# A change to a kernel

A Trainium2 kernel in raw Bass for eight cores. Each change is traced through the code before it is run; then its result is given, and at the end why.

## The inputs

From the reference program:

~~~python
D_MODEL = 1024
BATCH = 16
SEQ = 2048
DEPTH = 1
DEC_BATCH = 8
DEC_SEQ = 32
PAST_LEN = 1024
CHUNK = 64
PLE_DIM = 256
EPS = 1e-6
NEG_INF = -1e30
N_HEADS_A = 16
HEAD_DIM_A = 64
ATT_WIDTH = N_HEADS_A * HEAD_DIM_A
LEFT_CHUNKS = 8
ATT_PAST = LEFT_CHUNKS * CHUNK
BAND = ATT_PAST + CHUNK
REL_CLIP = 128
SSM_EXPAND = 2
D_INNER = SSM_EXPAND * D_MODEL
SSM_HEAD_DIM = 64
N_HEADS_S = D_INNER // SSM_HEAD_DIM
N_GROUPS = 4
HEADS_PER_GROUP = N_HEADS_S // N_GROUPS
D_STATE = 128
SSM_CONV = 4
CONV_DIM = D_INNER + 2 * N_GROUPS * D_STATE
D_FF = 3 * D_MODEL
FFN_CONV = 3
IN_SIZES = (ATT_WIDTH, ATT_WIDTH, ATT_WIDTH, D_INNER, CONV_DIM, N_HEADS_S, 2 * D_MODEL)
N_IN = 3 * ATT_WIDTH + D_INNER + CONV_DIM + N_HEADS_S + 2 * D_MODEL
def setup_inputs(seed: int = 0) -> dict:
    key = jax.random.key(seed)
    ks = jax.random.split(key, 40)
    f32 = jnp.float32
    def nrm(k, shape, s):
        return s * jax.random.normal(k, shape, f32)
    l_att = min(ATT_PAST, PAST_LEN)
    dt0 = jnp.exp(jax.random.uniform(ks[20], (DEPTH, N_HEADS_S), f32, math.log(1e-3), math.log(1e-1)))
    dt_bias = dt0 + jnp.log(-jnp.expm1(-dt0))
    a_log = jnp.log(jax.random.uniform(ks[21], (DEPTH, N_HEADS_S), f32, 1.0, 16.0))
    return {
        'x_prompt': nrm(ks[0], (BATCH, SEQ, D_MODEL), 1.0),
        'x_sample': nrm(ks[1], (DEC_BATCH, DEC_SEQ, D_MODEL), 1.0),
        'cache_k': nrm(ks[2], (DEPTH, DEC_BATCH, l_att, N_HEADS_A, HEAD_DIM_A), 1.0),
        'cache_v': nrm(ks[3], (DEPTH, DEC_BATCH, l_att, N_HEADS_A, HEAD_DIM_A), 1.0),
        'state_ssm': nrm(ks[4], (DEPTH, DEC_BATCH, N_HEADS_S, SSM_HEAD_DIM, D_STATE), 0.1),
        'state_conv_ssm': nrm(ks[5], (DEPTH, DEC_BATCH, SSM_CONV - 1, CONV_DIM), 1.0),
        'state_conv_ffn': nrm(ks[6], (DEPTH, DEC_BATCH, FFN_CONV - 1, 2 * D_FF), 1.0),
        'p_prompt': nrm(ks[7], (DEPTH, BATCH, SEQ, PLE_DIM), 1.0),
        'p_sample': nrm(ks[8], (DEPTH, DEC_BATCH, DEC_SEQ, PLE_DIM), 1.0),
        'g_mix': 1.0 + nrm(ks[9], (DEPTH, D_MODEL), 0.05),
        'w_in': nrm(ks[10], (DEPTH, D_MODEL, N_IN), D_MODEL ** -0.5),
        'b_gate': nrm(ks[11], (DEPTH, 2 * D_MODEL), 0.01),
        'g_q': 1.0 + nrm(ks[12], (DEPTH, HEAD_DIM_A), 0.05),
        'g_k': 1.0 + nrm(ks[13], (DEPTH, HEAD_DIM_A), 0.05),
        'rel_bias': nrm(ks[14], (DEPTH, N_HEADS_A, 2 * REL_CLIP + 1), 0.1),
        'conv_ssm_w': nrm(ks[15], (DEPTH, SSM_CONV, CONV_DIM), SSM_CONV ** -0.5),
        'conv_ssm_b': nrm(ks[16], (DEPTH, CONV_DIM), 0.01),
        'dt_bias': dt_bias,
        'a_log': a_log,
        'd_skip': 1.0 + nrm(ks[17], (DEPTH, N_HEADS_S), 0.1),
        'g_ssm': 1.0 + nrm(ks[18], (DEPTH, D_INNER), 0.05),
        'w_proj_a': nrm(ks[19], (DEPTH, ATT_WIDTH, D_MODEL), ATT_WIDTH ** -0.5),
        'w_proj_b': nrm(ks[22], (DEPTH, D_INNER, D_MODEL), D_INNER ** -0.5),
        'w_out': nrm(ks[23], (DEPTH, D_MODEL, D_MODEL), D_MODEL ** -0.5),
        'g_ffn': 1.0 + nrm(ks[24], (DEPTH, D_MODEL), 0.05),
        'w_up': nrm(ks[25], (DEPTH, D_MODEL, 2 * D_FF), D_MODEL ** -0.5),
        'ffn_conv_w': nrm(ks[26], (DEPTH, FFN_CONV, 2 * D_FF), FFN_CONV ** -0.5),
        'ffn_conv_b': nrm(ks[27], (DEPTH, 2 * D_FF), 0.01),
        'w_down': nrm(ks[28], (DEPTH, D_FF, D_MODEL), D_FF ** -0.5),
        'g_ple': 1.0 + nrm(ks[29], (DEPTH, D_MODEL), 0.05),
        'w_ple_gate': nrm(ks[30], (DEPTH, D_MODEL, D_MODEL), D_MODEL ** -0.5),
        'w_ple': nrm(ks[31], (DEPTH, PLE_DIM, D_MODEL), PLE_DIM ** -0.5),
    }
~~~

## The kernel

This version passes the check below. Parts that the changes do not touch are left out, as marked.

~~~python
import numpy as np
from contextlib import ExitStack
import concourse.bass as bass
import concourse.mybir as mybir
from concourse.bass_utils import run_bass_kernel_spmd
F32 = mybir.dt.float32
BF16 = mybir.dt.bfloat16
AF = mybir.ActivationFunctionType
ALU = mybir.AluOpType
AX = mybir.AxisListType
EPS = 1e-6
D = 1024
# ... lines 13 to 16 left out
for _name, _w in [('gmix', 8), ('gffn', 8), ('gple', 8), ('gq', 1), ('gk', 1), ('bgate', 16), ('cw', 96), ('cb', 24),
                  ('fw', 144), ('fb', 48), ('dtb', 32), ('alog', 32), ('dskip', 16), ('gssm', 16), ('ch', 16)]:
# ... lines 19 to 24 left out
    def at(self, t, u=0, back=0):
        return self.handle, self.step * max(0, t * self.per + u + 1 - back)
    def inc(self, t, u=0):
        assert self.count == t * self.per + u, (self.handle, self.count, t, u)
        self.count += 1
        return self.handle, self.step
class Tile:
    def __init__(self, t, kind, s, ti, NT):
        self.t, self.s, self.ti = t, s, ti
        self.sample = kind == 's'
        self.bs = 32 if self.sample else 128
        self.nb = 1 if self.sample else 4
        self.ncol = self.bs * self.nb
        self.first = self.sample or ti == 0
        self.last = self.sample or ti == NT - 1
        self.t0 = 0 if self.sample else ti * 512
# ... lines 41 to 45 left out
        else:
            groups = []
            for kbs in ([(-1,), (0,), (-4, 1), (-3, 2), (-2, 3)] if ti else [(0,), (1, 3), (2,)]):
                c, g = 0, []
                for kb in kbs:
                    q0, q1 = max(kb, 0), min(kb + 4, 3)
                    g.append((self.cur if kb >= 0 else 1 - self.cur, kb % 4, 128, q0, q1 - q0 + 1, c, kb - q0 + 4))
                    c += 128 * (q1 - q0 + 1)
                groups.append(g)
        for g in groups:
            near, far = [], []
            for (_, _, nk, q0, n, c, k) in g:
# ... lines 58 to 61 left out
                elif k == 3:
# ... lines 63 to 67 left out
def build(SEQ, NSEQ=2, SAMPLE=True):
# ... lines 69 to 110 left out
    W_V, W_Q, W_DT, W_X, W_Z = 0, 2, 6, (7, 8, 10, 11, 13, 15), (9, 12, 14, 16)
# ... lines 112 to 116 left out
    W_PB = len(plan)
# ... lines 118 to 129 left out
        for (wap, r0, nk, c0, ncol) in plan[j]:
# ... lines 131 to 141 left out
    for i, T in enumerate([T for T in tiles if T.last]):
        T.e = i
    NTILES = len(tiles)
    n = 0
    for T in tiles:
        T.ub = n
        n += 8 * T.nu
    stg_base, n = [], 0
    for T in tiles:
        if T.last:
            stg_base.append(n)
            n += 8 + 2 * T.nb
    with ExitStack() as st:
        def sb(name, shape, dt):
            return st.enter_context(nc.sbuf_tensor(name, list(shape), dt))
        def sig(name, per, step=1):
            return Sig(st.enter_context(nc.semaphore(name)), per, step)
        xt = sb("xt", [128, 4, D], F32)
        hTw = sb("hTw", [128, 8, 516], BF16)
        hT = hTw[:, :, 4:516]
# ... lines 162 to 174 left out
        uhalo = sb("uhalo", [128, 48, 2], F32)
        cst = sb("cst_sb", [128, NCST], F32)
        mk = sb("mk_sb", [128, 6, 128], BF16)
        identf = sb("identf", [128, 128], F32)
# ... lines 179 to 184 left out
        PS = st.enter_context(nc.psum_tensor("PS", [128, 4096], F32))
        def bank(i):
            return PS[:, i * 512:(i + 1) * 512]
        def bankb(i):
            return PS[:, i * 512:(i + 1) * 512].bitcast(BF16)
        def C(name, i=0, n=1):
            return cst[:, _off[name] + i:_off[name] + i + n]
# ... lines 192 to 195 left out
        aneg = C('alog', 0, 32)
# ... lines 197 to 202 left out
        def sc2(i):
            return PS[:, i * 1024:(i + 1) * 1024].rearrange("p (h c) -> p h c", h=2)
# ... lines 205 to 211 left out
        t1 = R1[:, :, :].rearrange("p c t -> p (c t)").bitcast(F32)[:, 0:4096].rearrange("p (c t) -> p c t", c=8)
# ... lines 213 to 230 left out
        def x_tm(T, b):
            return kTb[1 - T.cur][:, :, :].rearrange("p c t -> p (c t)")[:, (b % 2) * 2048:(b % 2 + 1) * 2048]
        def yg(T, b):
            return vb[1 - T.cur][:, :, :].rearrange("p b c -> p (b c)")[:, (b % 2) * 2048:(b % 2 + 1) * 2048]
        def dg(T):
            return vb[1 - T.cur][:, :, :].rearrange("p b c -> p (b c)")[:, 4096:4224]
        exo_all = sm[:, 0:384].rearrange("p (b c) -> p b c", c=96)
        a_hi_all = sm[:, 384:448].bitcast(BF16)
        a_lo_all = sm[:, 448:512].bitcast(BF16)
        ssy = ssb[:, 8:16]
        tmpB = [scr_f(i * 2048, 512) for i in range(2)]
        cac = [[scr_f(o, 512) for o in (4096 + k * 4096, 6144 + k * 4096, k * 2048)] for k in range(2)]
        gl = [scr_f(12288 + i * 2048, 512) for i in range(2)]
        pet = scr_b(16384, 1024).rearrange("p (c t) -> p c t", c=2)
        def cv2(i):
# ... lines 246 to 251 stand in the diff
        l_cst, l_mk, l_id, l_bx = (sig(n, 1, 16) for n in ("l_cst", "l_mk", "l_id", "l_bx"))
        l_hst, l_ck = (sig(n, 1, 16) for n in ("l_hst", "l_ck"))
        l_cv = sig("l_cv", 4, 16)
        l_w = [sig("l_w%d" % i, 1, 16) for i in range(NSLOT)]
        o_w = [sig("o_w%d" % i, 1, 16) for i in range(NSLOT)]
        l_x = [sig("l_x%d" % i, 1, 16) for i in range(4)]
        l_xr = [sig("l_xr%d" % i, 1, 16) for i in range(4)]
        o_y = [sig("o_y%d" % i, 1, 16) for i in range(4)]
        l_pe = sig("l_pe", 1, 16)
# ... lines 261 to 267 stand in the diff
        d_past = sig("d_past", 4)
        p_qk, a_qsq, p_qn, a_qln, a_qrs, d_qk = (sig(n, 16) for n in ("p_qk", "a_qsq", "p_qn", "a_qln", "a_qrs", "d_qk"))
        d_knf, p_kt, a_kst = (sig(n, 8) for n in ("d_knf", "p_kt", "a_kst"))
        p_v, a_v, d_vst = (sig(n, 8) for n in ("p_v", "a_v", "d_vst"))
        p_z, a_z = sig("p_z", 16), sig("a_z", 16)
        p_x, a_xc, d_xt, a_xs = sig("p_x", 24), sig("a_xc", 24), sig("d_xt", 72), sig("a_xs", 24)
        p_dt, d_dt = sig("p_dt", 1), sig("d_dt", 1)
        p_sc, a_ex, d_pt, p_pv = (sig(n, 1) for n in ("p_sc", "a_ex", "d_pt", "p_pv"))
        a_dln, a_drc, d_ya = (sig(n, 8) for n in ("a_dln", "a_drc", "d_ya"))
        a_dt, d_ac, p_cum, a_cum, d_spl, d_w2 = sig("a_dt", 3), sig("d_ac", 4), sig("p_cum", 2), sig("a_cum", 1), sig("d_spl", 10), sig("d_w2", 1)
        l_seg, l_sc = sig("l_seg", 16, 16), sig("l_sc", 8, 16)
        o_seg = sig("o_seg", 1, 16)
        p_cb, a_cb, p_xm, a_xm = sig("p_cb", 4), sig("a_cb", 4), sig("p_xm", 12), sig("a_xm", 12)
        p_seg, a_dec, d_xw, d_m, p_y, p_yo, p_st = (sig(n, 16) for n in ("p_seg", "a_dec", "d_xw", "d_m", "p_y", "p_yo", "p_st"))
        d_tm, d_yv, g_yg, g_hd, d_hs, a_hb = (sig(n, 16) for n in ("d_tm", "d_yv", "g_yg", "g_hd", "d_hs", "a_hb"))
# ... lines 283 to 289 stand in the diff
        def w_loads(i):
            return sum(len(plan[k]) if k < NPLAN else 1 for k in range(i % NSLOT, i + 1, NSLOT))
        def last_use(t, j):
            T = tiles[t]
            if j < W_Q:
                return p_v.at(t, (j + 1) * T.nb - 1)
            if j < W_DT:
                return p_qk.at(t, 4 * (j - W_Q) + 3)
            if j == W_DT:
                return p_dt.at(t)
            if j in W_X:
                return p_x.at(t, 4 * W_X.index(j) + 3)
            if j in W_Z:
                return p_z.at(t, (W_Z.index(j) + 1) * T.nb - 1)
            if j < W_PA:
                return p_g.at(t, 4 * (j - W_G) + 3)
# ... lines 306 to 311 left out
            if j < W_D:
                return p_u.at(t, 4 * (j - W_U) + 3)
# ... lines 314 to 317 left out
        def pe_program(pe):
            def mm_fm(out, slot, c, src, ncol, nk=8, koff=0, start=True, stop=True):
                ins = None
                for kc in range(nk):
                    ins = pe.matmul(out, lhsT=slot[:, kc, c * 128:(c + 1) * 128], rhs=src[:, koff + kc, 0:ncol],
                                    start=(start and kc == 0), stop=(stop and kc == nk - 1))
                return ins
            def mm_tm(out, slot, src, b, bs, nk=8, ncols=512, koff=0, start=True, stop=True):
                ins = None
                for kc in range(nk):
                    ins = pe.matmul(out, lhsT=src[:, koff + kc, b * 128: b * 128 + bs], rhs=slot[:, kc, 0:ncols],
                                    start=(start and kc == 0), stop=(stop and kc == nk - 1))
# ... lines 330 to 334 left out
            def rms_T(T, w, b):
# ... lines 336 to 339 left out
                for kc in range(8):
                    ins = pe.transpose(out=bankb(6 + b % 2)[:, kc * 128: kc * 128 + T.bs], in_=xnb[b % 2][0:T.bs, kc * 128:(kc + 1) * 128],
                                       identity=identb[0:T.bs, 0:T.bs])
                ins.then_inc(*p_xT.inc(T.t, u))
            def qk_norm(T, c):
# ... lines 345 to 348 left out
                if c >= 8 and T.last:
# ... lines 350 to 352 left out
                    for b in range(T.nb):
                        ins = pe.transpose(out=bank(4)[0:T.bs, b * 128:(b + 1) * 128], in_=knf[:, T.cols(b)], identity=identf[:, :])
                    ins.then_inc(*p_kt.inc(T.e, c - 8))
            def v_proj(T):
                nb = T.nb
                if T.t > 0 and tiles[T.t - 1].last:
                    pe.wait_ge(*a_end.at(tiles[T.t - 1].e, 5))
                for u in range(2 * nb):
                    blk, b = divmod(u, nb)
                    if b == 0:
                        slot = weights(T, W_V + blk)
                    if blk == 0:
                        pe.wait_ge(*d_hT.at(T.t, b))
                    if u >= 2:
                        pe.wait_ge(*a_v.at(T.t, u - 2))
                        if T.last:
                            pe.wait_ge(*d_vst.at(T.e, u - 2))
                    elif u == 1 and nb == 1:
                        pe.wait_ge(*a_v.at(T.t, 0))
                    mm_tm(bank(4 + u % 2)[0:T.bs, :], slot, hT, b, T.bs).then_inc(*p_v.inc(T.t, u))
            def qk(T):
                t, ncol = T.t, T.ncol
                for c in range(16):
                    if c % 4 == 0:
                        slot = weights(T, W_Q + c // 4)
                    if c == 0 and t > 0:
                        pe.wait_ge(*d_p.at(t - 1, 15))
                    elif c == 2:
                        pe.wait_ge(*a_v.at(t, 2 * T.nb - 1))
                        if T.last:
                            pe.wait_ge(*d_vst.at(T.e, 2 * T.nb - 1))
                    elif c >= 4:
                        pe.wait_ge(*d_qk.at(t, c - 4))
                    mm_fm(bank((0, 1, 5, 6)[c % 4])[:, 0:ncol], slot, c % 4, hT, ncol).then_inc(*p_qk.inc(t, c))
# ... lines 387 to 389 left out
            def z_unit(T, u):
                blk, b = divmod(u, T.nb)
                slot = weights(T, W_Z[blk])
                if u >= 2:
                    pe.wait_ge(*a_z.at(T.t, u - 2))
                mm_tm(bank(6 + u % 2)[0:T.bs, :], slot, hT, b, T.bs).then_inc(*p_z.inc(T.t, u))
            def dt_proj(T):
                slot, ins = weights(T, W_DT), None
                for b in range(T.nb):
                    ins = mm_tm(bank(3)[0:T.bs, 32 * b:32 * b + 32], slot, hT, b, T.bs, ncols=32)
                ins.then_inc(*p_dt.inc(T.t))
            def conv_half(T, pair, slot, c, width, half):
                t0, ins = 5 - width + 256 * half, None
                for kc in range(8):
                    ins = pe.matmul(cv2(pair)[:, half, 0:255 + width], lhsT=slot[:, kc, c * 128:(c + 1) * 128],
                                    rhs=hTw[:, kc, t0:t0 + 255 + width], start=(kc == 0), stop=(kc == 7))
                return ins
            def conv_sample(T, pair, slot, c, width, q0, row):
                pe.transpose(out=cv2(pair)[:, 0, 0:width - 1], in_=row, identity=identf[q0:q0 + width - 1, q0:q0 + width - 1])
                ins = None
                for kc in range(8):
                    ins = pe.matmul(cv2(pair)[:, 0, width - 1:width + 31], lhsT=slot[:, kc, c * 128:(c + 1) * 128], rhs=hTw[:, kc, 4:36],
                                    start=(kc == 0), stop=(kc == 7))
                return ins
            def x_proj(T):
# ... lines 415 to 417 left out
                if T.last:
# ... lines 419 to 421 left out
                for c in range(24):
                    slot = weights(T, W_X[c // 4])
                    if c >= 3:
                        pe.wait_ge(*d_xt.at(t, 3 * (c - 3) + 2))
                    if T.sample:
                        q0 = 32 * (c // 8)
                        conv_sample(T, c % 3, slot, c % 4, 4, q0, xt[q0:q0 + 3, 1, (c % 8) * 128:(c % 8 + 1) * 128]).then_inc(*p_x.inc(t, c))
                    else:
                        conv_half(T, c % 3, slot, c % 4, 4, 0)
                        conv_half(T, c % 3, slot, c % 4, 4, 1).then_inc(*p_x.inc(t, c))
                    for u in z_after(T, c):
                        z_unit(T, u)
            def scores(T, j):
# ... lines 435 to 440 left out
                for (sl, bk, nk, q0, n, c, k) in T.units[j % T.nu][0]:
                    for half in range(2):
                        p0 = half * 64
                        ins = pe.matmul(sc2(j % 2)[0:nk, half, c: c + n * nq], lhsT=kTb[sl][p0:p0 + 64, hp, bk * 128: bk * 128 + nk],
                                        rhs=qT[p0:p0 + 64, hp, q0 * 128: q0 * 128 + n * nq], start=True, stop=True, skip_group_check=True)
                ins.then_inc(*p_sc.inc(T.ub + j))
            def values(T, j):
# ... lines 448 to 451 left out
                elif first and hp == 1:
                    pe.wait_ge(*a_cum.at(T.t, 1 if T.sample else 0))
                    pe.wait_ge(*d_spl.at(T.t, 9))
                elif first and T.last and hp == 0:
                    pe.wait_ge(*a_kst.at(T.e, 7))
                ins = None
                for i, (sl, bk, nk, q0, n, c, k) in enumerate(T.units[j % T.nu][0]):
                    cols, w, start = slice(q0 * 128, q0 * 128 + n * nq), n * nq, first and i == 0
# ... lines 460 to 483 left out
            def ssd_sums(T):
# ... lines 485 to 496 left out
                pe.transpose(out=bank(7)[0:n, 128:128 + nt], in_=lnd[0:nt, 0:n], identity=identf[0:nt, 0:nt]).then_inc(*p_cum.inc(t, 1))
            def ssd_cb(T, b):
# ... lines 499 to 501 left out
                elif b > 0:
# ... lines 503 to 509 left out
            def ssd_x(T, b, k):
# ... lines 511 to 516 left out
                for i, c in enumerate(((16, 17, 18, 19, 0, 1, 2, 3), range(4, 12), range(12, 16))[k]):
                    ins = pe.transpose(out=bankb(4)[0:nt, i * 128:(i + 1) * 128], in_=R1[:, c, cb], identity=identb)
# ... lines 519 to 555 left out
            def ssd_yT(T, b, k):
                t, nt, nb = T.t, T.bs, T.nb
                bk = 4 + k if b == nb - 1 else 4
                if k == 0:
# ... lines 560 to 562 left out
                    elif b + 2 < nb:
# ... lines 564 to 566 left out
                elif b < nb - 1:
# ... lines 568 to 573 left out
            def gate(T, c):
                if c >= 2:
                    pe.wait_ge(*a_gt.at(T.t, c - 2))
                mm_fm(bank(2 + c % 2)[:, 0:T.ncol], weights(T, W_G + c // 4), c % 4, hT, T.ncol).then_inc(*p_g.inc(T.t, c))
            def proj_a(T, c):
# ... lines 579 to 581 left out
                elif c >= 2:
# ... lines 583 to 612 left out
            def merge(T):
                t, ncol, bs, nb = T.t, T.ncol, T.bs, T.nb
                pe.wait_ge(*d_yb.at(t, 4 * nb - 1))
                for c in range(8):
                    if c % 2 == 0:
                        slot = weights(T, W_PB + c // 2).rearrange("p k (h n) -> p (k h) n", h=2)
                    if c < 2:
                        pe.wait_ge(*d_pa.at(t, 6 + c))
                    else:
                        pe.wait_ge(*d_pb.at(t, 2 * (c - 2)))
                    ins = None
                    for kc in range(16):
                        ins = pe.matmul(bank(c % 2)[:, 0:ncol], lhsT=slot[:, kc, (c % 2) * 128:(c % 2 + 1) * 128], rhs=ybT[:, 0:nb, kc, 0:bs], start=(kc == 0), stop=(kc == 15))
                    ins.then_inc(*p_pb.inc(t, c))
                pe.wait_ge(*d_pb.at(t, 15))
                slots = [weights(T, W_O + half) for half in range(2)]
                for u in range(2 * nb):
                    b, half = divmod(u, 2)
                    if u >= 2:
                        pe.wait_ge(*d_o.at(t, u - 2))
                    mm_tm(bank(u % 2)[0:bs, :], slots[half], mT, b, bs).then_inc(*p_o.inc(t, u))
                    if half == 0 and b >= 2:
# ... lines 635 to 640 stand in the diff
                if T.sample:
                    pe.wait_ge(*l_uh.at(0, 2))
                    pe.wait_ge(*d_hT.at(t, 2 * nb - 1))
                else:
                    pe.wait_ge(*d_hT.at(t, nb + 1))
                for c in range(24):
# ... lines 647 to 666 stand in the diff
                        pe.wait_ge(*g_gu.at(t, 8 * kg + 7))
                        for b in range(nb):
                            if half == 1 and kg == 0:
# ... lines 670 to 675 stand in the diff
                            elif b == nb - 1:
                                ins.then_inc(*p_dk.inc(t, 2 * half + kg))
            def ple(T, N):
                t, bs, nb = T.t, T.bs, T.nb
                rms_T(T, 2, 0)
                pe.wait_ge(*l_pe.at(t))
                for u in range(2 * nb):
                    half, b = divmod(u, nb)
                    if b == 0:
                        slotg = weights(T, W_P + 2 * half)
                    if u == 0:
                        slotp = weights(T, W_P + 1)[:, 0:4, :].rearrange("p (k h) n -> p h k n", h=2)
                    if half == 0:
                        if b + 1 < nb:
                            rms_T(T, 2, b + 1)
                        pe.wait_ge(*d_hT.at(t, 2 * nb + b))
# ... lines 692 to 694 left out
                    elif u == 1 and nb == 1:
                        pe.wait_ge(*d_p.at(t, 0))
                    mm_tm(bank(bg)[0:bs, :], slotg, hT, b, bs)
                    mm_tm(bank(bg + 1)[0:bs, :], slotp[:, half], pet, b, bs, nk=2).then_inc(*p_p.inc(t, u))
                    if half == 1 and N is not None and b < N.nb:
                        rms_T(N, 0, b)
            def states_out(T):
                e = T.e
                pe.wait_ge(*d_p.at(T.t, 4 * T.nb - 1))
                for q in range(4):
                    ins = None
                    for k in range(4):
                        c = 4 * q + k
                        ins = pe.transpose(out=bank(q)[:, k * 128:(k + 1) * 128], in_=hst[:, c * 128:(c + 1) * 128], identity=identf[:, :])
                    ins.then_inc(*p_end.inc(e, q))
                pe.transpose(out=bank(4)[0:72, 0:128], in_=xhalo[:, :, :].rearrange("p c r -> p (c r)"), identity=identf[:, :]).then_inc(*p_end.inc(e, 4))
                pe.transpose(out=bank(5)[0:96, 0:128], in_=uhalo[:, :, :].rearrange("p c r -> p (c r)"), identity=identf[:, :]).then_inc(*p_end.inc(e, 5))
# ... lines 712 to 715 left out
            for T in tiles:
# ... lines 717 to 725 left out
                if T.last:
                    states_out(T)
        def act_program(act):
            def rms_A(T, w, b):
                t, u, bs = T.t, T.nb * (w - 1) + b, T.bs
                sc = ssb[:, 4 * (b % 2):4 * (b % 2) + 4]
                if w == 1:
                    act.wait_ge(*d_o.at(t, 2 * b + 1))
# ... lines 734 to 737 left out
                act.activation(out=junk[0:bs, :], in_=xt[0:bs, b, :], func=AF.Square, accum_out=sc[0:bs, 0:1]).then_inc(*a_sq.inc(t, u))
                act.wait_ge(*a_sq.at(t, u))
                act.activation(out=sc[0:bs, 1:2], in_=sc[0:bs, 0:1], func=AF.Ln, scale=1.0 / D, bias=EPS).then_inc(*a_rln.inc(t, u))
                act.wait_ge(*a_rln.at(t, u))
                act.activation(out=sc[0:bs, 2:3], in_=sc[0:bs, 1:2], func=AF.Exp, scale=-0.5).then_inc(*a_rms.inc(t, u))
# ... lines 743 to 747 left out
            def rms_rs(T):
                bs, nb = T.bs, T.nb
                act.wait_ge(*a_sq0.at(T.t, nb - 1))
                act.activation(out=ssb[0:bs, 20:20 + nb], in_=ssb[0:bs, 16:16 + nb], func=AF.Ln, scale=1.0 / D, bias=EPS).then_inc(*a_ln0.inc(T.t))
                act.wait_ge(*a_ln0.at(T.t))
                act.activation(out=ssb[0:bs, 24:24 + nb], in_=ssb[0:bs, 20:20 + nb], func=AF.Exp, scale=-0.5).then_inc(*a_rms0.inc(T.t))
# ... lines 754 to 757 left out
            def qk_B(T, c):
# ... lines 759 to 761 left out
                act.activation(out=rs[i][:, 0:ncol], in_=bank(2 + 5 * i)[:, 0:ncol], func=AF.Ln, scale=1.0 / 64, bias=EPS).then_inc(*a_qln.inc(t, c))
                act.wait_ge(*a_qln.at(t, c))
                act.activation(out=rs[i][:, 0:ncol], in_=rs[i][:, 0:ncol], func=AF.Exp, scale=-0.5).then_inc(*a_qrs.inc(t, c))
                if c >= 8 and T.last:
# ... lines 766 to 769 left out
                    act.activation(out=stg[0:T.bs, n % 2, 0:T.nb * 128], in_=bank(4)[0:T.bs, 0:T.nb * 128], func=AF.Copy).then_inc(*a_kst.inc(T.e, c - 8))
            def v_evac(T):
                for u in range(2 * T.nb):
                    blk, b = divmod(u, T.nb)
                    act.wait_ge(*p_v.at(T.t, u))
                    act.activation(out=vbh[T.cur][0:T.bs, b, 8 * blk:8 * blk + 8, 0:64], in_=bank(4 + u % 2)[0:T.bs, :].rearrange("p (h d) -> p h d", d=64), func=AF.Copy).then_inc(*a_v.inc(T.t, u))
# ... lines 776 to 782 left out
            def x_conv(T):
                t = T.t
                for c in range(24):
                    act.wait_ge(*p_x.at(t, c))
                    act.wait_ge(*a_xs.at(t, c, back=3))
                    act.activation(out=cv_out(T, cacc[c % 3]), in_=cv_in(T, c % 3, 0), func=AF.Identity, scale=C('cw', c * 4), bias=C('cb', c)).then_inc(*a_xc.inc(t, c))
# ... lines 789 to 793 left out
            def dt_in(T):
# ... lines 795 to 799 left out
                act.activation(out=dtv, in_=lnx[0:nt, 0:n], func=AF.Ln, bias=1.0).then_inc(*a_dt.inc(t, 1))
# ... lines 801 to 808 left out
            def att_den(T, m):
# ... lines 810 to 814 left out
                act.activation(out=rden[m % 2][:, 0:T.ncol], in_=rden[m % 2][:, 0:T.ncol], func=AF.Exp, scale=-1.0).then_inc(*a_drc.inc(T.t, m))
            def attention(T):
                dt_in(T)
                for j in range(8 * T.nu):
# ... lines 819 to 823 left out
                    if T.sample:
                        act.activation(out=pT[j % 3][:, :, 0:128], in_=sc2(j % 2)[:, :, 0:128], func=AF.Exp, scale=0.125)
                        act.activation(out=pT[j % 3][0:32, :, 128:160], in_=sc2(j % 2)[0:32, :, 128:160], func=AF.Exp, scale=0.125).then_inc(*a_ex.inc(u))
                    else:
                        act.activation(out=pT[j % 3][:, :, 0:w], in_=sc2(j % 2)[:, :, 0:w], func=AF.Exp, scale=0.125).then_inc(*a_ex.inc(u))
# ... lines 829 to 836 left out
            def ssd_cb(T, b):
# ... lines 838 to 841 left out
                act.activation(out=cbm[b % 2][0:nt, :].rearrange("p (g i) -> p g i", g=4)[:, :, 0:nt],
                               in_=bank(4)[0:nt, :].rearrange("p (g i) -> p g i", g=4)[:, :, 0:nt], func=AF.Copy).then_inc(*a_cb.inc(t, b))
            def ssd_x(T, b, k):
# ... lines 845 to 849 left out
                if k == 0:
                    act.activation(out=bm_tm[b % 2][0:nt, :], in_=bankb(4)[0:nt, 0:512], func=AF.Copy)
                    act.activation(out=x[0:nt, 0:512], in_=bankb(4)[0:nt, 512:1024], func=AF.Copy).then_inc(*a_xm.inc(t, u))
                elif k == 1:
                    act.activation(out=x[0:nt, 512:1536], in_=bankb(4)[0:nt, :], func=AF.Copy).then_inc(*a_xm.inc(t, u))
                else:
                    act.activation(out=x[0:nt, 1536:2048], in_=bankb(4)[0:nt, 0:512], func=AF.Copy).then_inc(*a_xm.inc(t, u))
# ... lines 857 to 862 left out
            def ssd_hb(T, u):
# ... lines 864 to 866 left out
                act.activation(out=hbf[:, g * 512:(g + 1) * 512], in_=hst[:, g * 512:(g + 1) * 512], func=AF.Copy).then_inc(*a_hb.inc(T.t, u))
            def gate(T, c):
                th = stg[:, c % 2, 0:T.ncol]
                act.wait_ge(*p_g.at(T.t, c))
                if c == 0 and T.last:
# ... lines 872 to 875 left out
                act.activation(out=th, in_=bank(2 + c % 2)[:, 0:T.ncol], func=AF.Tanh, scale=0.5, bias=C('bgate', c)).then_inc(*a_gt.inc(T.t, c))
                act.wait_ge(*a_gt.at(T.t, c))
                act.activation(out=gates[:, c, 0:T.ncol], in_=th, func=AF.Copy, scale=0.5, bias=0.5).then_inc(*a_g.inc(T.t, c))
            def ssd_norm(T, b):
# ... lines 880 to 888 left out
                act.activation(out=sc[:, 1:2], in_=sc[:, 0:1], func=AF.Ln, scale=1.0 / 2048, bias=EPS).then_inc(*a_ssy.inc(t, 2 * b))
                act.wait_ge(*a_ssy.at(t, 2 * b))
                act.activation(out=sc[:, 2:3], in_=sc[:, 1:2], func=AF.Exp, scale=-0.5).then_inc(*a_ssy.inc(t, 2 * b + 1))
# ... lines 892 to 911 left out
                    if g == 1 and b > 0:
                        ssd_norm(T, b - 1)
                    for c in range(4 * u // nb, 4 * (u + 1) // nb):
                        gate(T, c)
                ssd_norm(T, nb - 1)
                ssd_hb(T, 4 * nb - 1)
            def merge(T):
                for b in range(T.nb):
                    rms_A(T, 1, b)
            def gelu(T, c):
                act.wait_ge(*d_ut.at(T.t, 4 * c + 3))
                if c >= 2:
                    act.wait_ge(*g_gu.at(T.t, c - 2))
                act.activation(out=gl[c % 2][:, 0:T.ncol], in_=cac[0][c % 3][:, 0:T.ncol], func=AF.Gelu_apprx_tanh).then_inc(*a_gl.inc(T.t, c))
            def ffn(T):
                t = T.t
# ... lines 928 to 937 stand in the diff
                for b in range(T.nb):
                    rms_A(T, 2, b)
            def ple(T, N):
                for u in range(2 * T.nb):
                    b, i = u % T.nb, (u % T.nb) % 2
                    act.wait_ge(*p_p.at(T.t, u))
                    if u >= 2:
                        act.wait_ge(*d_p.at(T.t, 2 * (u - 2) + 1))
                    elif u == 1 and T.nb == 1:
                        act.wait_ge(*d_p.at(T.t, 1))
                    act.activation(out=sgt[i][0:T.bs, :], in_=bank(2 * i)[0:T.bs, :], func=AF.Sigmoid).then_inc(*a_p.inc(T.t, u))
                    if N is not None:
                        if u < N.nb:
                            rms_sq(N, u)
                        if u == 3:
                            rms_rs(N)
            def states_out(T):
                e = T.e
                for q in range(6):
                    w, rows = (512, 128) if q < 4 else (128, 72 if q == 4 else 96)
                    act.wait_ge(*p_end.at(e, q))
                    act.activation(out=est[0:rows, q * 512:q * 512 + w], in_=bank(q)[0:rows, 0:w], func=AF.Copy).then_inc(*a_end.inc(e, q))
# ... lines 960 to 966 left out
            for T in tiles:
                if T.sample:
                    act.wait_ge(*l_hst.at(0))
                    act.activation(out=hbf[:], in_=hst[:], func=AF.Copy).then_inc(*a_init.inc(0))
# ... lines 971 to 982 left out
                if T.last:
                    states_out(T)
        def dve_program(dve):
            def rms_A(T, w, b):
# ... lines 987 to 991 left out
                else:
                    sc = ssb[:, 4 * (b % 2):4 * (b % 2) + 4]
                    dve.wait_ge(*a_rms.at(t, u - T.nb))
                    dve.tensor_scalar(out=xnb[b % 2][0:bs, :], in0=xt[0:bs, b, :], scalar1=sc[0:bs, 2:3], scalar2=None, op0=ALU.mult).then_inc(*d_xn.inc(t, u))
            def rms_B(T, w, b):
# ... lines 997 to 999 left out
                if w < 2 and b == 0 and not T.sample:
                    dve.wait_ge(*d_past.at(t, 2 * w, back=1))
                    if w == 0 and T.first:
                        dve.wait_ge(*d_p0.at(T.s))
                    dve.tensor_copy(out=hTw[:, :, old[w]], in_=past[:, :, 4 * w:4 * w + 3 - w]).then_inc(*d_past.inc(t, 2 * w))
                dve.tensor_tensor(out=hT[:, :, b * 128: b * 128 + bs], in0=bankb(6 + b % 2).rearrange("p (k t) -> p k t", k=8)[:, :, 0:bs],
                                  in1=C(('gmix', 'gffn', 'gple')[w], 0, 8).unsqueeze(2).to_broadcast([128, 8, bs]), op=ALU.mult).then_inc(*d_hT.inc(t, u))
# ... lines 1007 to 1010 left out
            def qk(T, c):
                t, ncol, i = T.t, T.ncol, c % 2
                src, g = bank((0, 1, 5, 6)[c % 4])[:, 0:ncol], C('gk' if c >= 8 else 'gq')
                dst = qT[:, c, 0:ncol] if c < 8 else kTb[T.cur][:, c - 8, 0:ncol]
                dve.wait_ge(*a_qrs.at(t, c))
                if c == 0 and t > 0 and tiles[t - 1].last:
                    dve.wait_ge(*o_end.at(tiles[t - 1].e, 5))
                if c >= 8 and T.last:
# ... lines 1019 to 1029 left out
            def x_conv(T):
# ... lines 1031 to 1034 left out
                dve.tensor_tensor(out=dtr[0:T.bs, 0:T.nb, :], in0=bank(3)[0:T.bs, 0:32 * T.nb].rearrange("p (b c) -> p b c", c=32),
                                  in1=C('dtb', 0, 32)[0:T.bs, :].unsqueeze(1).to_broadcast([T.bs, T.nb, 32]), op=ALU.add).then_inc(*d_dt.inc(t))
                for c in range(24):
                    dve.wait_ge(*a_xc.at(t, c))
                    if T.last:
                        dve.tensor_copy(out=xhalo[:, c, :], in_=cv2(c % 3)[:, 0 if T.sample else 1, n:n + 3])
                    for k in range(3):
                        if k:
                            dve.wait_ge(*d_xt.at(t, 3 * c + k - 1))
                        dve.scalar_tensor_tensor(out=cv_out(T, cacc[c % 3]), in0=cv_in(T, c % 3, k + 1), scalar=C('cw', c * 4 + k + 1),
                                                 in1=cv_out(T, cacc[c % 3]), op0=ALU.mult, op1=ALU.add).then_inc(*d_xt.inc(t, 3 * c + k))
            def att_p(T, j):
# ... lines 1047 to 1051 left out
                for (c, w, e0, nk) in T.units[j % T.nu][1]:
                    pv = p[0:nk, :, c:c + w]
                    ins = dve.tensor_tensor(out=pv, in0=pv, in1=Et[0:nk, 2 * hp:2 * hp + 2, e0:e0 + w], op=ALU.mult)
# ... lines 1055 to 1139 left out
            def ssd_yb(T, b, k):
# ... lines 1141 to 1143 left out
                dve.tensor_tensor(out=ybT[:, b, 4 * k:4 * k + 4, 0:nt], in0=bank(bk).rearrange("p (k t) -> p k t", k=4)[:, :, 0:nt],
                                  in1=C('gssm', 4 * k, 4).unsqueeze(2).to_broadcast([128, 4, nt]), op=ALU.mult).then_inc(*d_yb.inc(t, 4 * b + k))
            def proj_a(T, c):
                dve.wait_ge(*p_pa.at(T.t, c))
                dve.wait_ge(*a_g.at(T.t, c))
                dve.tensor_tensor(out=t1[:, c, 0:T.ncol], in0=bank(c % 2)[:, 0:T.ncol], in1=gates[:, c, 0:T.ncol], op=ALU.mult).then_inc(*d_pa.inc(T.t, c))
# ... lines 1150 to 1168 left out
            def merge(T):
                t, ncol, bs, nb = T.t, T.ncol, T.bs, T.nb
                dve.wait_ge(*a_g.at(t, 15))
                for c in range(8):
# ... lines 1173 to 1175 left out
                    dve.tensor_tensor(out=tmpB[c % 2][:, 0:ncol], in0=bank(c % 2)[:, 0:ncol], in1=gates[:, 8 + c, 0:ncol], op=ALU.mult).then_inc(*d_pb.inc(t, 2 * c))
                    dve.wait_ge(*d_pb.at(t, 2 * c))
                    dve.tensor_tensor(out=mT[:, c, 0:ncol], in0=t1[:, c, 0:ncol], in1=tmpB[c % 2][:, 0:ncol], op=ALU.add).then_inc(*d_pb.inc(t, 2 * c + 1))
                for u in range(2 * nb):
                    b, half = divmod(u, 2)
                    dve.wait_ge(*p_o.at(t, u))
                    if half == 0:
                        dve.wait_ge(*l_x[b].at(t))
                    xs = xt[0:bs, b, half * 512:(half + 1) * 512]
                    dve.tensor_tensor(out=xs, in0=xs, in1=bank(u % 2)[0:bs, :], op=ALU.add).then_inc(*d_o.inc(t, u))
                    if half == 0 and b >= 1:
                        rms_A(T, 1, b - 1)
                    if half == 1 and b >= 2:
                        rms_B(T, 1, b - 2)
                if nb > 1:
                    rms_B(T, 1, nb - 2)
# ... lines 1192 to 1208 stand in the diff
                    dve.wait_ge(*p_d.at(t, u))
                    xs = xt[0:bs, b, half * 512:(half + 1) * 512]
                    dve.tensor_tensor(out=xs, in0=xs, in1=bank(b)[0:bs, :], op=ALU.add).then_inc(*d_d.inc(t, u))
                    if half == 1:
                        if b >= 2:
                            rms_B(T, 2, b - 2)
                        rms_A(T, 2, b)
                for b in range(max(0, nb - 2), nb):
                    rms_B(T, 2, b)
            def ple(T, N):
                t, bs, nb = T.t, T.bs, T.nb
                for u in range(2 * nb):
                    half, b = divmod(u, nb)
                    i = b % 2
                    dve.wait_ge(*a_p.at(t, u))
                    dve.tensor_tensor(out=sgt[i][0:bs, :], in0=sgt[i][0:bs, :], in1=bank(2 * i + 1)[0:bs, :], op=ALU.mult).then_inc(*d_p.inc(t, 2 * u))
                    dve.wait_ge(*d_p.at(t, 2 * u))
                    xs = xt[0:bs, b, half * 512:(half + 1) * 512]
                    dve.tensor_tensor(out=xs, in0=xs, in1=sgt[i][0:bs, :], op=ALU.add).then_inc(*d_p.inc(t, 2 * u + 1))
                    if N is not None:
# ... lines 1229 to 1234 left out
            def first_norm(T, b0):
                if T.first and not T.sample:
                    dve.memset(past[:], 0.0).then_inc(*d_p0.inc(T.s))
# ... lines 1238 to 1241 left out
            dve.tensor_tensor(out=tmpE, in0=tmpE, in1=C('ch', 0, 16).unsqueeze(2).to_broadcast([128, 16, 256]), op=ALU.subtract).then_inc(*d_const.inc(0, 0))
            dve.wait_ge(*a_const.at(0, 0))
            dve.memset(Et[64:128, :, 0:64], 0.0).then_inc(*d_const.inc(0, 1))
            dve.wait_ge(*a_const.at(0, 1))
            dve.tensor_scalar(out=aneg, in0=aneg, scalar1=-1.0, scalar2=None, op0=ALU.mult).then_inc(*d_const.inc(0, 2))
            dve.tensor_scalar(out=C('bgate', 0, 16), in0=C('bgate', 0, 16), scalar1=0.5, scalar2=None, op0=ALU.mult).then_inc(*d_const.inc(0, 3))
            dve.wait_ge(*l_mk.at(0))
            dve.tensor_tensor(out=dskT[:], in0=identb.unsqueeze(1).to_broadcast([128, 16, 128]), in1=C('dskip', 0, 16).unsqueeze(2).to_broadcast([128, 16, 128]),
                              op=ALU.mult).then_inc(*d_const.inc(0, 4))
            dve.wait_ge(*d_const.at(0, 3))
            first_norm(tiles[0], 0)
            for b in range(4):
                rms_B(tiles[0], 0, b)
                if b < 2:
                    rms_A(tiles[0], 0, b + 2)
            for T in tiles:
                if T.first and not T.sample:
                    if T.s > 0:
# ... lines 1260 to 1265 stand in the diff
                    qk(T, c)
                x_conv(T)
                attention(T)
                ssd(T)
                merge(T)
                ffn(T)
                ple(T, tiles[T.t + 1] if T.t + 1 < NTILES else None)
        def pool_program(pool):
            issued = [0]
            def load_weights(T, upto):
                while issued[0] < min(T.t * NPLAN + upto, NTILES * NPLAN):
                    i = issued[0]
                    issued[0] += 1
                    (t, j), s = divmod(i, NPLAN), i % NSLOT
                    if i >= NSLOT:
# ... lines 1281 to 1291 left out
            def ssd_hd(T, u):
                g = u % 4
                hv = hst[:, g * 512:(g + 1) * 512].rearrange("p (h d) -> p h d", h=8)
                if u == 0:
                    pool.wait_ge(*a_cum.at(T.t, 1 if T.sample else 0))
                    if T.sample:
                        pool.wait_ge(*l_hst.at(0))
                        pool.wait_ge(*a_init.at(0))
                    elif T.first:
                        pool.wait_ge(*d_init.at(T.s, 0))
# ... lines 1302 to 1309 left out
            def geglu(T, c):
                pool.wait_ge(*a_gl.at(T.t, c))
                pool.wait_ge(*d_ut.at(T.t, 4 * c + 3))
                pool.tensor_tensor(out=R1[:, c, 0:T.ncol], in0=gl[c % 2][:, 0:T.ncol], in1=cac[1][c % 3][:, 0:T.ncol], op=ALU.mult).then_inc(*g_gu.inc(T.t, c))
# ... lines 1314 to 1317 left out
            for T in tiles:
# ... lines 1319 to 1333 left out
                else:
                    pool.dma_start(out=pet[:], in_=ppT[T.s, :, T.t0:T.t0 + 512].rearrange("(c p) t -> p c t", p=128)).then_inc(*l_pe.inc(T.t))
# ... lines 1336 to 1342 left out
        def sp_program(sp):
            def x_load(T, b):
                if T.sample:
                    if b == 0:
                        sp.dma_start(out=xt[0:32, 0, :], in_=xsm).then_inc(*l_x[0].inc(T.t))
                else:
                    sp.dma_start(out=xt[:, b, :], in_=xp[T.s, T.t0 + b * 128: T.t0 + (b + 1) * 128, :]).then_inc(*l_x[b].inc(T.t))
            def xr_load(T, b):
                if T.sample:
                    sp.dma_start(out=xr[0:32, 0, :], in_=xsm).then_inc(*l_xr[0].inc(T.t))
                else:
                    sp.dma_start(out=xr[:, b, :], in_=xp[T.s, T.t0 + b * 128: T.t0 + (b + 1) * 128, :]).then_inc(*l_xr[b].inc(T.t))
# ... lines 1355 to 1385 left out
            def y_store(T, N):
                if N is not None:
# ... lines 1388 to 1390 left out
                if T.sample:
                    sp.wait_ge(*d_p.at(T.t, 3))
                    sp.dma_start(out=ysm, in_=xt[0:32, 0, :]).then_inc(*o_y[0].inc(T.t))
                    return
                for b in range(4):
                    sp.wait_ge(*d_p.at(T.t, 2 * (4 + b) + 1))
                    sp.dma_start(out=yp[T.s, T.t0 + b * 128: T.t0 + (b + 1) * 128, :], in_=xt[:, b, :]).then_inc(*o_y[b].inc(T.t))
                if N is not None:
# ... lines 1399 to 1401 left out
            def states_store(T):
                sd, cd, fd = (ssms[0], cssms[0], cffns[0]) if T.sample else (ssmp[T.s], cssmp[T.s], cffnp[T.s])
                for q in range(6):
# ... lines 1405 to 1407 left out
                    elif q == 4:
# ... lines 1409 to 1413 left out
            sp.dma_start(out=identf[:], in_=mk_d[:, 0:128]).then_inc(*l_id.inc(0))
# ... lines 1415 to 1419 left out
            for T in tiles:
                if T.sample:
# ... lines 1422 to 1425 left out
                    for i in range(3):
                        sp.dma_start(out=xt[32 * i:32 * i + 3, 1, :], in_=st_conv[:, 1024 * i:1024 * (i + 1)]).then_inc(*l_xh.inc(0, i))
                        sp.dma_start(out=xt[32 * i:32 * i + 2, 2:4, :], in_=st_ffn[:, 2048 * i:2048 * (i + 1)].rearrange("p (a c) -> p a c", a=2)).then_inc(*l_uh.inc(0, i))
                if T.t == 0:
                    spill(0, W_DT)
                if T.last:
# ... lines 1432 to 1438 left out
                if T.last:
# ... lines 1440 to 1452 left out
def _consts(g_mix, g_ffn, g_ple, g_q, g_k, b_gate, conv_ssm_w, conv_ssm_b, ffn_conv_w, ffn_conv_b, dt_bias, a_log, d_skip, g_ssm, rel_bias):
# ... lines 1454 to 1465 left out
    fw = np.asarray(ffn_conv_w, np.float32)
    cst[:, _off['fw']:_off['fw'] + 144] = fw.T.reshape(48, 128, 3).transpose(1, 0, 2).reshape(128, 144)
    cst[:, _off['fb']:_off['fb'] + 48] = fm(ffn_conv_b, 48)
# ... lines 1469 to 1473 left out
    cst[:, _off['ch']:_off['ch'] + 16] = tab[:, 256][None, :]
# ... lines 1475 to 1541 left out
~~~

## The check

Each version is built for the chip and then run in the instruction-level simulator with its race detector on. The run must end, and the outputs must be finite and agree with the reference within bounds. A version can fail by a data race, a semaphore race, a deadlock, NaN or inf, wrong values, a read of memory that it has not written, or a refusal by the build. The simulator fills memory that was never written with NaN and refuses most reads of bytes that still belong to an earlier tile. The race detector takes semaphore waits and drains, with what follows from them, as order. Queue order serves between TensorE's matmuls and transposes, except in the row-tile case below; on another engine it does not order a compute instruction's write after an earlier compute instruction's read, whatever the distance. It also counts as data races, when nothing orders them, two engines on one PSUM bank and 32-partition quadrant, reads included; two matmuls from different row tiles of one tiling mode into one bank and quadrant; and two Pool instructions in which different Q7 cores both read or both write the same 16 partitions, the cores being counted from each operand's start partition. A wait on an engine's compute instruction covers its earlier compute instructions. Most reads of SBUF or PSUM bytes last written under another tensor's name are refused, padding included.

## Change 1, to the kernel above

~~~diff
--- before.py
+++ after.py
@@ -246,6 +246,9 @@
             return PS[:, i * 1024:(i + 1) * 1024].rearrange("p (h c) -> p h c", h=2)
         def cv_in(T, i, k):
             return cv2(i)[:, 0, k:k + 32] if T.sample else cv2(i)[:, :, k:k + 256]
+        def fcv(T, i, k, n=None):
+            o = (2 * i + 1) * 512 - 2 + k
+            return PS[:, o:o + (T.ncol if n is None else n)]
         def cv_out(T, buf):
             return buf[:, 0:32] if T.sample else buf.rearrange("p (h t) -> p h t", h=2)
         sgt = [scr_f(8192 + i * 2048, 512) for i in range(2)]
@@ -261,7 +264,7 @@
         o_st = [sig("o_st%d" % i, 1, 16) for i in range(2)]
         l_xh, l_uh = sig("l_xh", 3, 16), sig("l_uh", 3, 16)
         d_const, a_const = sig("d_const", 5), sig("a_const", 2)
-        d_init, d_p0, a_init = sig("d_init", 2), sig("d_p0", 1), sig("a_init", 1)
+        d_init, d_p0, a_init = sig("d_init", 3), sig("d_p0", 1), sig("a_init", 1)
         a_sq0, a_ln0, a_rms0 = sig("a_sq0", 4), sig("a_ln0", 1), sig("a_rms0", 1)
         a_sq, a_rln, a_rms = (sig(n, 8) for n in ("a_sq", "a_rln", "a_rms"))
         d_xn, p_xT, d_hT = (sig(n, 12) for n in ("d_xn", "p_xT", "d_hT"))
@@ -283,7 +286,8 @@
         a_ss, a_ssy, d_dg, p_ybT, d_yb = sig("a_ss", 4), sig("a_ssy", 8), sig("d_dg", 4), sig("p_ybT", 16), sig("d_yb", 16)
         p_g, a_gt, a_g, p_pa, d_pa, p_pb, d_pb = (sig(n, k) for n, k in (("p_g", 16), ("a_gt", 16), ("a_g", 16), ("p_pa", 8), ("d_pa", 8), ("p_pb", 8), ("d_pb", 16)))
         p_o, d_o = sig("p_o", 8), sig("d_o", 8)
-        p_u, a_uc, d_ut, a_gl, g_gu = sig("p_u", 48), sig("a_uc", 48), sig("d_ut", 96), sig("a_gl", 24), sig("g_gu", 24)
+        p_u, a_uh, a_uc, d_ut, a_gl, g_gu = sig("p_u", 48), sig("a_uh", 48), sig("a_uc", 48), sig("d_ut", 96), sig("a_gl", 24), sig("g_gu", 24)
+        a_uo = sig("a_uo", 48)
         p_d, p_dk, d_d = sig("p_d", 8), sig("p_dk", 4), sig("d_d", 8)
         p_p, a_p, d_p = sig("p_p", 8), sig("a_p", 8), sig("d_p", 16)
         p_end, a_end, o_end = sig("p_end", 6), sig("a_end", 6), sig("o_end", 6, 16)
@@ -635,6 +639,11 @@
                         rms_T(T, 1, b - 2)
                 for b in range(max(0, nb - 2), nb):
                     rms_T(T, 1, b)
+            def ffn_cols(T, pair, slot, c, t0, t1):
+                ins = None
+                for kc in range(8):
+                    ins = pe.matmul(fcv(T, pair, 2 + t0, t1 - t0), lhsT=slot[:, kc, c * 128:(c + 1) * 128], rhs=hT[:, kc, t0:t1], start=(kc == 0), stop=(kc == 7))
+                return ins
             def ffn(T):
                 t, ncol, bs, nb = T.t, T.ncol, T.bs, T.nb
                 pe.wait_ge(*d_o.at(t, 2 * nb - 1))
@@ -647,20 +656,18 @@
                     if c % 2 == 0:
                         slot = weights(T, W_U + c // 2).rearrange("p k (h n) -> p (k h) n", h=2)
                     if c == 0 and not T.sample:
-                        for u in range(4):
-                            conv_half(T, u, slot[:, 8 * (u % 2):8 * (u % 2) + 8, :], u // 2, 3, 0)
+                        for u in range(3):
+                            ffn_cols(T, u, slot[:, 8 * (u % 2):8 * (u % 2) + 8, :], u // 2, 0, 256)
                         pe.wait_ge(*d_hT.at(t, 2 * nb - 1))
                     for k in range(2):
                         u, ch = 2 * c + k, 24 * k + c
                         if u >= 4:
                             pe.wait_ge(*d_ut.at(t, 2 * (u - 4) + 1))
+                            pe.wait_ge(*a_uo.at(t, u - 4))
                         if T.sample:
                             q0 = 32 * (ch // 16)
-                            conv_sample(T, u % 4, slot[:, 8 * k:8 * k + 8, :], c % 2, 3, q0, xt[q0:q0 + 2, 2 + ch % 16 // 8, (ch % 8) * 128:(ch % 8 + 1) * 128]).then_inc(*p_u.inc(t, u))
-                        else:
-                            if u >= 4:
-                                conv_half(T, u % 4, slot[:, 8 * k:8 * k + 8, :], c % 2, 3, 0)
-                            conv_half(T, u % 4, slot[:, 8 * k:8 * k + 8, :], c % 2, 3, 1).then_inc(*p_u.inc(t, u))
+                            pe.transpose(out=fcv(T, u % 4, 0, 2), in_=xt[q0:q0 + 2, 2 + ch % 16 // 8, (ch % 8) * 128:(ch % 8 + 1) * 128], identity=identf[q0:q0 + 2, q0:q0 + 2])
+                        ffn_cols(T, u % 4, slot[:, 8 * k:8 * k + 8, :], c % 2, 256 if u < 3 and not T.sample else 0, ncol).then_inc(*p_u.inc(t, u))
                 for half in range(2):
                     for kg in range(3):
                         slot = weights(T, W_D + 3 * half + kg)
@@ -670,6 +677,7 @@
                                 pe.wait_ge(*d_d.at(t, b))
                             elif kg == 0 and b % 2 == 0:
                                 pe.wait_ge(*d_ut.at(t, 2 * (44 + b // 2) + 1))
+                                pe.wait_ge(*a_uo.at(t, 44 + b // 2))
                             ins = mm_tm(bank(b)[0:bs, :], slot, R1, b, bs, koff=8 * kg, start=(kg == 0), stop=(kg == 2))
                             if kg == 2:
                                 ins.then_inc(*p_d.inc(t, half * nb + b))
@@ -928,10 +936,19 @@
                 for c in range(24):
                     for k in range(2):
                         u, ch = 2 * c + k, 24 * k + c
+                        if not T.sample:
+                            if u >= 4:
+                                act.wait_ge(*d_ut.at(t, 2 * (u - 4) + 1))
+                            elif u == 0:
+                                act.wait_ge(*d_o.at(t, 2 * T.nb - 1))
+                            act.activation(out=fcv(T, u % 4, 0, 2), in_=uhalo[:, ch, :], func=AF.Copy).then_inc(*a_uh.inc(t, u))
                         act.wait_ge(*p_u.at(t, u))
+                        if not T.sample:
+                            act.wait_ge(*a_uh.at(t, u))
                         if c >= 3:
                             act.wait_ge(*g_gu.at(t, c - 3))
-                        act.activation(out=cv_out(T, cac[k][c % 3]), in_=cv_in(T, u % 4, 0), func=AF.Identity, scale=C('fw', ch * 3), bias=C('fb', ch)).then_inc(*a_uc.inc(t, u))
+                        act.activation(out=cac[k][c % 3][:, 0:T.ncol], in_=fcv(T, u % 4, 0), func=AF.Identity, scale=C('fw', ch * 3), bias=C('fb', ch)).then_inc(*a_uc.inc(t, u))
+                        act.activation(out=uhalo[:, ch, :], in_=fcv(T, u % 4, T.ncol, 2), func=AF.Copy).then_inc(*a_uo.inc(t, u))
                     if c >= 1:
                         gelu(T, c - 1)
                 gelu(T, 23)
@@ -1192,17 +1209,15 @@
                 rms_A(T, 1, nb - 1)
                 rms_B(T, 1, nb - 1)
             def ffn(T):
-                t, bs, nb, n = T.t, T.bs, T.nb, 32 if T.sample else 256
+                t, bs, nb = T.t, T.bs, T.nb
                 for c in range(24):
                     for k in range(2):
-                        u, ch, acc = 2 * c + k, 24 * k + c, cv_out(T, cac[k][c % 3])
+                        u, ch, acc = 2 * c + k, 24 * k + c, cac[k][c % 3][:, 0:T.ncol]
                         dve.wait_ge(*a_uc.at(t, u))
-                        if T.last:
-                            dve.tensor_copy(out=uhalo[:, ch, :], in_=cv2(u % 4)[:, 0 if T.sample else 1, n:n + 2])
                         for tap in range(1, 3):
                             if tap == 2:
                                 dve.wait_ge(*d_ut.at(t, 2 * u))
-                            dve.scalar_tensor_tensor(out=acc, in0=cv_in(T, u % 4, tap), scalar=C('fw', ch * 3 + tap),
+                            dve.scalar_tensor_tensor(out=acc, in0=fcv(T, u % 4, tap), scalar=C('fw', ch * 3 + tap),
                                                      in1=acc, op0=ALU.mult, op1=ALU.add).then_inc(*d_ut.inc(t, 2 * u + tap - 1))
                 for u in range(2 * nb):
                     half, b = divmod(u, nb)
@@ -1260,6 +1275,7 @@
                         dve.wait_ge(*a_end.at(T.s - 1, 5))
                     dve.memset(hst[:], 0.0).then_inc(*d_init.inc(T.s, 0))
                     dve.memset(hbf[:], 0.0).then_inc(*d_init.inc(T.s, 1))
+                    dve.memset(uhalo[:], 0.0).then_inc(*d_init.inc(T.s, 2))
                 if T.last:
                     v_out(T)
                 for c in range(16):
~~~

### Trace

**Step 1. The hunks, in order.**
1. `fcv(T, i, k, n)`: a view of `PS` from column `(2*i+1)*512 - 2 + k`, `T.ncol` wide by default.
2. `d_init` goes from 2 to 3 per sequence.
3. New semaphores `a_uh` and `a_uo`, 48 per tile each.
4. PE `ffn_cols`: eight matmuls into `fcv(T, pair, 2 + t0, t1 - t0)` from `hT`.
5. PE `ffn`: three early halves in place of four, a wait on `a_uo` for `u - 4`, and for the sample a transpose into `fcv(T, u % 4, 0, 2)`.
6. PE down projection: a wait on `a_uo` 44 and 45 beside `d_ut`.
7. ACT `ffn`: copies `uhalo` into PSUM (`a_uh`), runs the first tap from `fcv`, then copies the last two columns to `uhalo` (`a_uo`).
8. DVE `ffn`: loses its `uhalo` copy; the taps read `fcv`.
9. DVE: a memset of `uhalo` at each sequence start, unit 2 of `d_init`.

**Step 2. Where fcv falls.** For i = 0, the view at k = 0 begins at column 510: two columns of bank 0, then 510 columns of bank 1. At k = 2 it is exactly bank 1. For i = 3 the view at k = 0 begins at 3582, two columns of bank 6 and then bank 7; at k = 512 with n = 2 it is 4094 to 4095, the end of PS. Pair i therefore owns banks 2i (halo) and 2i+1 (body). A matmul with t0 = 0 and t1 = 512 covers one bank and no more, which meets the one-bank limit. With t0 = 256 it covers 256 columns of the same bank. The first half's group has stopped by then, so clearing the written-bits on the second start does no harm: nothing accumulates into the first half again. ACT and DVE views crossing a bank boundary are reads, and `sc2` views already cross banks. Each DVE tap has one PSUM tensor input, `in1=acc` being in SBUF. The shapes agree at 512 or 32.

**Step 3. Early matmuls and the norm's banks.** Could the early products land in banks still used by `rms_T`? That routine uses banks 6 and 7. The early loop is u = 0, 1, 2, so it writes banks 1, 3 and 5, after `d_o.at(t, 2*nb-1)` has freed banks 0 and 1 of the merge. Pair 3, in bank 7, is written only after `d_hT.at(t, 2*nb - 1)`. That closes on the PE side.

On ACT, `a_uh` for u = 3 writes the tail of bank 6, which `rms_T` for b = 2 also fills. The only direct wait is `d_o` at u = 0. However, ACT first passes `p_u.at(t, 0)`, and PE increments it after waiting for the last `d_hT`. By u = 3 the norm has left bank 6. For u = 0 the write is to bank 0, free after `d_o`. No conflict here.

**Step 4. uhalo's contents.** Who writes these bytes before the first `a_uh` read? `dve.memset(uhalo[:], 0.0)` does, earlier in DVE's stream than the `d_o` increment that ACT waits for at u = 0, and a wait covers the engine's earlier instructions. The memset for a later sequence follows `a_end.at(T.s - 1, 5)`, which follows PE's transpose of `uhalo`. Between tiles, `a_uo` of tile t writes what `a_uh` of t+1 reads. The order comes through gelu, g_gu and the down projection for most units, and for u = 46 and 47 by way of the later ACT rms increments, which reach DVE and return in `d_o`. In one tile, `a_uh` is waited for by ACT itself before `a_uo` overwrites the same two entries. Sound. The sample tile does not read `uhalo`; its PE transpose supplies the two columns from `xt` after `l_uh`.

**Step 5. Reuse after four units.** Trip u = 4 reuses pair 0. PE waits `d_ut.at(t, 1)` and `a_uo.at(t, 0)`, so both readers of bank 1 are done. ACT's `a_uh` for u = 4 waits `d_ut.at(t, 1)`, so DVE's tap 1 read of column 511 in bank 0 is done; ACT's own earlier read of columns 510 and 511 was `a_uc` 0, which DVE waited for. At u = 47 the same holds with `d_ut` index 87 and `a_uo` 43. At the end, the down projection takes banks 0 to 3 behind u = 44 and 45, with `d_ut` and `a_uo` both awaited. The reuse side is fully guarded.

**Step 6. Two readers of one unit.** What orders `a_uo` against the DVE taps of the *same* unit? ACT issues, with no wait between them:

`act.activation(out=cac[k][c % 3]..., in_=fcv(T, u % 4, 0), ...).then_inc(*a_uc.inc(t, u))`
`act.activation(out=uhalo[:, ch, :], in_=fcv(T, u % 4, T.ncol, 2), ...).then_inc(*a_uo.inc(t, u))`

Of ACT's increments, DVE waits only on `dve.wait_ge(*a_uc.at(t, u))`, then reads `fcv(T, u % 4, 1)` and `fcv(T, u % 4, 2)`.

At t = 0, u = 0: `a_uc` reaches 1. DVE may now read bank 0 column 511 and bank 1 columns 0 to 510. ACT at the same moment begins its read of bank 1 columns 510 and 511. Both cover all 128 partitions, so every quadrant of bank 1 is shared. The second ACT instruction lies after the one whose increment DVE waits for, so that wait does not cover it. In the other direction, ACT waits for no `d_ut` of unit 0 before `a_uo`; its `d_ut` wait is for u - 4. The waits on `a_uo` stand only in PE's program. Nothing orders the two reads.

Do reads count? The Trainium skill's PSUM page says two engines in one bank and quadrant collide, ScalarE read with VectorE read included, even on disjoint columns. The check counts it likewise. The removed lines had DVE make this copy itself, so only one engine read the bank after `a_uc`.

The sample has the same shape: bank 2i+1, ACT at columns 30 and 31, DVE at columns up to 31.

**Step 7. The remaining places.** ACT's writes to PSUM are F32 from F32 `uhalo`, legal. `d_init` increments 0, 1, 2 keep the count's order. No cyclic wait was found: PE's wait on `a_uo` u - 4 needs ACT to finish only unit u - 4, whose inputs PE has already issued. Values look right: the three taps see columns t-2, t-1 and t.

**Step 8. Weighing.** One fault stands: `a_uo` and the DVE taps read bank 2i+1 together, unordered, in all 48 units of every tile. It is met at the first unit of the first tile, before any output, and likely overlaps in time as well, since both start on the completion of `a_uc`. The race detector should report a PSUM bank conflict between ACT and DVE in the FFN.

Verdict before the run: it fails with a data race (chance of passing: 4 in 100).

### Result

The version failed with a data race.

~~~text
PsumBankConflict: PSUM bank conflict (core 0): DVE READ(PS) and the earlier Activation READ(PS) both use PSUM bank 1, partitions 0-31, and nothing orders them: the earlier instruction is Activation instruction #283 and engine DVE is only synchronized with Activation instructions through #282.
Prior Instruction I-29619 : ACT Activation out=[dt.float32@uhalo_set:[[96, 128], [1, 2]]] in=[dt.float32@PS_set+1022:[[4096, 128], [1, 2]], 0, 1, 0] func=ActivationFunctionType.Copy  update:S[a_uo]++1
Current Instruction I-39772 : DVE TensorScalarPtr out=[dt.float32@SCR_set+1024:[[5120, 128], [1, 512]]] in=[dt.float32@PS_set+511:[[4096, 128], [1, 512]], dt.float32@cst_sb_set+163:[[466, 128], [1, 1]], dt.float32@SCR_set+1024:[[5120, 128], [1, 512]]] op0=AluOpType.mult reverse0=False op1=AluOpType.add reverse1=False apply_transpose=False is_tensor_scalar_addr=False is_scalar_tensor_tensor=True is_tensor_tensor_scan=False negate_second_output=False  update:S[d_ut]++1
~~~

## Trying a fix

Step 6 found this fault. Activation instruction #283 is the `a_uo` copy reading PS+1022 in bank 1; DVE's tap 1, at PS+511, is synchronized only through #282, the `a_uc` instruction. DVE must wait for the copy instead: its one wait serves both taps, all 48 units and the sample.

~~~diff
--- before.py
+++ after.py
@@ -1214,5 +1214,5 @@
                     for k in range(2):
                         u, ch, acc = 2 * c + k, 24 * k + c, cac[k][c % 3][:, 0:T.ncol]
-                        dve.wait_ge(*a_uc.at(t, u))
+                        dve.wait_ge(*a_uo.at(t, u))
                         for tap in range(1, 3):
                             if tap == 2:
~~~

`a_uo` follows `a_uc` on ACT, so one wait covers the first tap's result and both bank reads. ACT returns to the pair only at `a_uh` of u + 4, behind `d_ut` of u. No cycle arises, since `a_uo` of u needs nothing from DVE's unit u, and no count changes. The remaining risk is a second fault that the early stop hid, in the new halo columns, the split matmul groups or the sample tile, whose place in the tile order is likely last. Chance of passing: 86 in 100.

The patched version passed the check.

The run confirms that DVE's wait on `a_uo` orders the two reads; the patched version was not run on a chip. This cures the fault and gives up the overlap of ACT's tail copy with DVE's taps. PE's two waits on `a_uo` are now redundant. "ACT returns to the pair only at `a_uh`" is false for the sample, which skips `a_uh`.

## Why change 1 failed

The rule comes from the message and from the PSUM page of the Trainium skill: two engines in one bank and quadrant collide, reads included. In the first kernel DVE itself made the `uhalo` copy, after `dve.wait_ge(*a_uc.at(t, u))`, so one engine read these columns in its own stream. A chip would be harmed when the two reads overlap in time: the page measured `PSUM_COLLISION` and wrong data for a ScalarE read with a VectorE read.

The trace in hindsight. Step 6 decided it.

Step 4 is too narrow in "for most units": `gelu(T, 23)` follows units 46 and 47 on ACT, so the gelu path covers all 48. Step 4 is false in "does not read `uhalo`": the sample is a last tile, and `states_out` transposes `uhalo` for it; only the sample's FFN does not read it.

Step 8 is loose in "both start on the completion of `a_uc`": only DVE waits on `a_uc`; ACT's copy follows that activation in ACT's own stream with no wait between them.

The patched version keeps the `fcv` geometry, the `uhalo` memset and the three early units, so the simulator settles the doubts of steps 2 to 4 and the values of step 7. It also bears out the reuse of step 5, with PE's waits on `a_uo` still in place.

To carry over. When a PSUM read moves from one engine to another, check whether it sits before or after the instruction whose increment the other reader of that bank waits on; two reads of one bank and quadrant by ScalarE and VectorE need an order too.
